# A change to a kernel

A Trainium2 kernel in raw Bass for eight cores. Each change is traced through the code before it is run; then its result is given, and at the end why.

## The inputs

From the reference program:

~~~python
D_MODEL = 2048
BATCH = 2
SEQ = 8192
DEPTH = 1
DEC_BATCH = 128
DEC_SEQ = 4
PAST_LEN = 16384
PAGE_SIZE = 128
HEAD_DIM = 64
N_HEADS = D_MODEL // (2 * HEAD_DIM)
N_KV_HEADS = 4
GROUP = N_HEADS // N_KV_HEADS
ATT_W = N_HEADS * HEAD_DIM
KV_W = N_KV_HEADS * HEAD_DIM
WINDOW = 128
BLOCK = WINDOW
D_CONV = D_MODEL // 2
CONV_W = 31
N_BRANCH = 2
D_FF = 4 * D_MODEL
IN_W = ATT_W + 2 * KV_W + 2 * D_CONV + N_BRANCH * D_MODEL
EPS = 1e-6
NEG = -1e30
ATTN_SCALE = HEAD_DIM ** -0.5
kernel_name = "hybrid_swa_sink_conformer_gated_decode_step"
def setup_inputs(seed: int = 0) -> dict:
    key = jax.random.key(seed)
    ks = jax.random.split(key, 24)
    f32 = jnp.float32
    def nrm(k, shape, scale):
        return jax.random.normal(k, shape, f32) * scale
    return {
        "x_prompt": nrm(ks[0], (BATCH, SEQ, D_MODEL), 1.0),
        "x_sample": nrm(ks[1], (DEC_BATCH, DEC_SEQ, D_MODEL), 1.0),
        "cache_k": nrm(ks[2], (DEPTH, DEC_BATCH, WINDOW, N_KV_HEADS, HEAD_DIM), 1.0),
        "cache_v": nrm(ks[3], (DEPTH, DEC_BATCH, WINDOW, N_KV_HEADS, HEAD_DIM), 1.0),
        "state_conv": nrm(ks[4], (DEPTH, DEC_BATCH, CONV_W - 1, D_CONV), 0.5),
        "norm1_g": 1.0 + nrm(ks[5], (DEPTH, D_MODEL), 0.02),
        "w_in": nrm(ks[6], (DEPTH, D_MODEL, IN_W), D_MODEL ** -0.5),
        "b_gate": nrm(ks[7], (DEPTH, N_BRANCH * D_MODEL), 0.01),
        "sink": nrm(ks[8], (DEPTH, N_HEADS), 0.5),
        "w_attn_o": nrm(ks[9], (DEPTH, ATT_W, D_MODEL), ATT_W ** -0.5),
        "conv_w": nrm(ks[10], (DEPTH, CONV_W, D_CONV), CONV_W ** -0.5),
        "conv_b": nrm(ks[11], (DEPTH, D_CONV), 0.01),
        "cln_g": 1.0 + nrm(ks[12], (DEPTH, D_CONV), 0.02),
        "cln_b": nrm(ks[13], (DEPTH, D_CONV), 0.01),
        "w_conv_o": nrm(ks[14], (DEPTH, D_CONV, D_MODEL), D_CONV ** -0.5),
        "w_out": nrm(ks[15], (DEPTH, D_MODEL, D_MODEL), D_MODEL ** -0.5),
        "norm2_g": 1.0 + nrm(ks[16], (DEPTH, D_MODEL), 0.02),
        "w_up": nrm(ks[17], (DEPTH, D_MODEL, D_FF), D_MODEL ** -0.5),
        "w_down": nrm(ks[18], (DEPTH, D_FF, D_MODEL), D_FF ** -0.5),
        "norm_f_g": 1.0 + nrm(ks[19], (D_MODEL,), 0.02),
    }
~~~

## The kernel

This version passes the check below. Parts that the changes do not touch are left out, as marked.

~~~python
import numpy as np
from contextlib import ExitStack
from dataclasses import dataclass
import concourse.bass as bass
import concourse.mybir as mybir
from concourse.bass_utils import run_bass_kernel_spmd
F32 = mybir.dt.float32
BF16 = mybir.dt.bfloat16
AF = mybir.ActivationFunctionType
ALU = mybir.AluOpType
AX = mybir.AxisListType
D = 2048
DFF = 8192
EPS = 1e-6
NEG = 1e30
SCALE = 0.125
NCORES = 8
NTOK = 2112
GROUPS = [dict(nb=5, b0=0, halo=128, samp=0), dict(nb=6, b0=5, halo=0, samp=0), dict(nb=5, b0=11, halo=0, samp=64)]
TMAX = 768
V_G1, V_G2, V_GF, V_BG, V_CB, V_LG, V_LB, V_SK, V_SS, V_N = 0, 16, 32, 48, 80, 88, 96, 104, 120, 121
class Done:
    def __init__(self, sem, step=1):
        self.sem, self.step, self.n, self.at = sem, step, 0, {}
    def out(self, *key):
        self.n += self.step
        self.at[key] = self.n
        return self.sem, self.step
    def of(self, *key):
        return self, self.at.get(key, 0)
    def all(self):
        return self, self.n
class Counting:
    def wait_ge(self, sem, v):
        return self
    def then_inc(self, sem, v):
        return self
    def matmul(self, **k):
        return self
    def transpose(self, **k):
        return self
    def activation(self, **k):
        return self
    def copy(self, **k):
        return self
    def memset(self, **k):
        return self
    def tensor_copy(self, **k):
        return self
    def tensor_tensor(self, **k):
        return self
    def tensor_scalar(self, **k):
        return self
    def scalar_tensor_tensor(self, **k):
        return self
    def tensor_reduce(self, **k):
        return self
    def copy_predicated(self, **k):
        return self
    def reciprocal(self, **k):
        return self
    def dma_start(self, **k):
        return self
class Engine:
    def __init__(self, e):
        self.e, self.seen = e, {}
    def wait_ge(self, done, v):
        if self.seen.get(id(done), 0) < v:
            self.seen[id(done)] = v
            self.e.wait_ge(done.sem, v)
# ... lines 71 to 89 left out
def build():
    nc = bass.Bass("TRN2", target_bir_lowering=False)
    es = ExitStack()
    with es:
        def din(name, shape, dt=F32):
            return nc.dram_tensor(name, list(shape), dt, kind="ExternalInput").ap()
        def dout(name, shape, dt=F32):
            return nc.dram_tensor(name, list(shape), dt, kind="ExternalOutput").ap()
# ... lines 98 to 107 left out
        vecs = din("vecs", [128, V_N])
# ... lines 109 to 117 left out
        uscr = nc.dram_tensor("uscr", [3, 8, 128, 800], BF16, kind="Internal").ap()
        sscr = nc.dram_tensor("sscr", [8, 128, 560], BF16, kind="Internal").ap()
        def sb(name, shape, dt):
            return es.enter_context(nc.sbuf_tensor(name, list(shape), dt))
        N_ = sb("N", [128, 16 * TMAX], BF16)
        R2 = sb("R2", [128, 16 * TMAX], F32)
        MIX = sb("MIX", [128, 12800], BF16)
        GT = sb("GT", [128, 6400], F32)
        wsl = [sb(f"w{i}", [128, 16, 512], BF16) for i in range(3)]
        TMP = sb("TMP", [128, 2304], F32)
        AT = sb("AT", [128, 4128], BF16)
        PTn = [sb(f"PTn{i}", [128, 128], BF16) for i in range(2)]
        ring = [sb(f"ring{i}", [128, 384], F32) for i in range(2)]
        wd = [sb(f"wd{i}", [128, 32, 32], BF16) for i in range(2)]
        vec = sb("vec", [128, V_N], F32)
# ... lines 133 to 139 left out
        RS = sb("RS", [128, TMAX], F32)
# ... lines 141 to 145 left out
        ps = [es.enter_context(nc.psum_tensor(f"ps{i}", [128, 512], F32)) for i in range(8)]
        psb = [p[:, :].bitcast(BF16) for p in ps]
        def done(name, step=1):
            return Done(es.enter_context(nc.semaphore(name)), step)
        MM, AC, VE, PO = done("pe_sums"), done("act_tiles"), done("dve_tiles"), done("pool_tiles")
# ... lines 151 to 158 left out
        L_X = [done(f"land_X{i}", 16) for i in range(4)]
# ... lines 160 to 163 left out
        r2f = R2[:, :]
# ... lines 165 to 171 left out
        PT = AT[:, 2080:2080 + 2048]
# ... lines 173 to 185 left out
        def mk(g):
            G = Grp()
# ... lines 188 to 209 left out
            def view(nk, c):
                nonlocal o
                v = r2b[:, o:o + nk * c].rearrange("p (k c) -> p k c", c=c)
                o += nk * c
                return v
# ... lines 215 to 245 left out
                G.Kc, G.vca, G.vcb = KcT, vca, vcb
                G.kS = G.kT[:, :, 128 + G.TP:128 + G.TP + 64].rearrange("p k (t q b) -> p k t q b", t=4, q=8)
            G.L = G.TP + 28
            size = (4 * G.L + (2048 if G.SA else 0)) * 2
            G.nX = min(4, 25600 // size)
            G.X, G.XS = [], []
            for i in range(G.nX):
                a = i * size // 2
                G.X.append(mxb[:, a:a + 4 * G.L].rearrange("p (g c) -> p g c", c=G.L))
                G.XS.append(mxb[:, a + 4 * G.L:a + 4 * G.L + 2048].rearrange("p (g r b) -> p g r b", g=4, b=16) if G.SA else None)
            G.nwd = 5 if G.SA else 8
            G.wd = wd + [gtf[:, 3328 + 512 * j + (1536 if G.SA else 0):3840 + 512 * j + (1536 if G.SA else 0)].bitcast(BF16)
                         .rearrange("p (a b) -> p a b", b=32) for j in range(G.nwd - 2)]
# ... lines 259 to 263 left out
        Gs = [mk(g) for g in range(len(GROUPS))]
        def stores_over(G, span):
            if G.g == 0:
                return []
            two = 4 * Gs[G.g - 1].NM
            return [L_y[j] for j in range(8) if span[0] < two * (j + 1) and two * j < span[1]]
        slabs = []
        for G in Gs:
# ... lines 272 to 281 left out
        def put(kind, G=None, **k):
            it = It(kind, G, **k)
            plan.append(it)
            return it
        def take(r, by, *key):
            at[r] = (at.get(r, -1) + 1) % len(rings[r])
            b = rings[r][at[r]]
            old = held.get(b)
            held[b] = (by, key)
            return b, old
        def slab():
            here[0] += 1
            put("slab", i=here[0])
        def dense(kind, G, by, *key, **k):
            b, free = take("d", by, *key)
            it = put(kind, G, i=here[0], b=b, free=free, **k)
            slab_last[here[0]] = (kind, G.g, it.a, it.m, it.c)
            return it
        nst = [0]
        acc = {}
        def stat(it, which):
            key = (it.G.g, which, it.c)
            it.free2 = acc.get(key)
            if it.free2 is None:
                acc[key] = (AC, ("sq0",) + key)
            else:
                it.n = nst[0]
                nst[0] += 1
                acc[key] = (PO, ("acc", it.n))
            G = it.G
            G.summed[which, it.c] = acc[key]
        nring = [0]
        def run(main, side=None, per=1.0):
            credit = 0.0
            for _ in main:
                credit += per
                while side is not None and credit >= 1.0:
                    credit -= 1.0
                    if next(side, "end") == "end":
                        side = None
            return side
        def drain(g):
            if g is not None:
                for _ in g:
                    pass
        def norm_first(G):
            put("xs_load", G)
            for x in range(2):
                b, free = take("d", AC, "rs", G.g, x)
                put("xs_sq", G, c=x, b=b, free=free)
                put("rstd1", G, c=x, b=b)
                for k in range(16):
                    put("xs_row", G, c=x, m=k)
# ... lines 335 to 348 left out
        def norm_apply(G):
            put("xa", G, m=0, a=1)
            put("xa", G, m=1, a=1)
            yield
            for k in range(16):
                put("xa_row", G, m=k)
                if k + 2 < 16:
                    put("xa", G, m=k + 2, a=1)
                yield
        def ua_stage(G, hf):
            slab()
            for m in range(4):
                for c in range(2):
                    dense("ua", G, AC, "ua", G.g, hf, m, c, a=hf, m=m, c=c)
                    yield
        def ub_stage(G, hf):
            slab()
            if hf == 0:
                put("ub0", G)
            for m in range(4):
                for c in range(2):
                    dense("ub", G, AC, "tu", G.g, hf, m, c, a=hf, m=m, c=c, n=nring[0])
                    nring[0] += 1
                    yield
            put("us", G, a=hf)
        def kv_stage(G):
# ... lines 375 to 386 left out
            put("kv1", G)
        def q_stage(G, hf):
            slab()
            for m in range(4):
                for c in range(2):
                    dense("q", G, VE, "q", G.g, hf, m, c, a=hf, m=m, c=c)
                    yield
        def conv_stage(G):
            for ch in range(G.nwd):
                put("wd", G, m=ch)
            yield
            for ch in range(G.nX):
                put("X", G, m=ch)
            yield
            for ch in range(8):
                got = [take("C", AC, "c", G.g, ch, j) for j in range(len(G.segs))]
                put("conv", G, m=ch, bs=tuple(b for b, _ in got), frees=tuple(f for _, f in got))
                if ch + G.nX < 8:
                    put("X", G, m=ch + G.nX)
                if ch + G.nwd < 8:
                    put("wd", G, m=ch + G.nwd)
                put("conv_out", G, m=ch, bs=tuple(b for b, _ in got))
                if ch:
                    put("csum", G, m=ch - 1)
                yield
            put("csum", G, m=7)
            yield
            two = []
            for c in range(2):
                b, free = take("C", AC, "lnM", G.g, c)
                b2, free2 = take("C", VE, "lnV", G.g, c)
                two.append(put("ln_sum", G, c=c, b=b, free=free, b2=b2, free2=free2))
            yield
            for c in range(2):
                put("ln_stat", G, c=c, b=two[c].b, b2=two[c].b2)
            yield
            tiles = [(ch, c) for c in range(2) for ch in range(8)]
            for k in range(16 + 4):
                if k < 16:
                    put("ln_e", G, m=tiles[k][0], c=tiles[k][1], n=k)
                if 0 <= k - 2 < 16:
                    put("ln_r", G, m=tiles[k - 2][0], c=tiles[k - 2][1], n=k - 2)
                if 0 <= k - 4 < 16:
                    put("ln", G, m=tiles[k - 4][0], c=tiles[k - 4][1])
                if k % 2:
                    yield
        def att_stage(G):
            if G.SA:
                put("kc", G)
                put("vs8", G)
            units = []
            for a in range(2):
                if a == 1 and G.SA:
                    units += [("s", p) for p in range(8)]
                units += [("p", i, a) for i in range(G.nb)]
            n = len(units)
            G.nu = n
            G.units = units
            for k in range(n + 3):
                x = units[k] if k < n else None
                if 0 <= k - 2 < n:
                    put("att_n" if units[k - 2][0] == "p" else "smp_n", G, m=k - 2, u=units[k - 2])
                if x and x[0] == "p":
                    b, free = take("S", AC, "cs", G.g, k, 0)
                    b2, free2 = take("S", AC, "cs", G.g, k, 1)
                    fresh = k < 2 or units[k - 1][0] == "s" or units[k - 2][0] == "s" or units[k - 2][2] != x[2]
                    put("att_s1", G, m=k, u=x, b=b, free=free, b2=b2, free2=free2, flag=fresh)
                elif x:
                    b, free = take("S", VE, "sa", G.g, k, 0)
                    b2, free2 = take("S", VE, "sa", G.g, k, 1)
                    put("smp_s", G, m=k, u=x, b=b, free=free, b2=b2, free2=free2)
                if x is None or x[0] == "p":
                    yield
                if x and x[0] == "p":
                    b, free = take("S", VE, "cp", G.g, k, 0)
                    b2, free2 = take("S", VE, "cp", G.g, k, 1)
                    put("att_s0", G, m=k, u=x, b=b, free=free, b2=b2, free2=free2)
                if 0 <= k - 3 < n:
                    y = units[k - 3]
                    if y[0] == "p":
                        flag = k % 2 == 1
                        b, free = take("O", AC if flag else VE, "ya", G.g, y[2], y[1])
                        put("att_v", G, m=k - 3, u=y, b=b, free=free, flag=flag)
                    else:
                        b, free = take("O", VE, "ya", G.g, 0, "s", y[1])
                        put("smp_v", G, m=k - 3, u=y, b=b, free=free)
                if 0 <= k - 2 < n:
                    y = units[k - 2]
                    if y[0] == "p":
                        b, free = take("T", VE, "pt", G.g, k - 2)
                        put("att_t", G, m=k - 2, u=y, b=b, free=free)
                    else:
                        b, free = take("T", AC, "pt", G.g, k - 2)
                        put("smp_t", G, m=k - 2, u=y, b=b, free=free)
                if 0 <= k - 1 < n:
                    put("att_e" if units[k - 1][0] == "p" else "smp_e", G, m=k - 1, u=units[k - 1])
                if k + 1 < n and units[k + 1] == ("s", 0):
                    put("qc", G)
                yield
        def gate_stage(G, cb, which):
            slab()
            for m in range(4):
                for c in range(2):
                    dense("gate", G, AC, "gate", G.g, which, cb, m, c, a=cb * 2 + which, m=m, c=c)
                    yield
        def mix_stage(G, cb, side=None):
            slab()
            if cb == 0:
                for m in range(4):
                    for c in range(2):
                        dense("ao", G, VE, "ao", G.g, cb, m, c, a=cb, m=m, c=c)
                        yield
                drain(side)
                for c in range(2):
                    for m in range(4):
                        dense("co", G, VE, "co", G.g, cb, m, c, a=cb, m=m, c=c)
                        yield
            else:
                for m in range(4):
                    for c in range(2):
                        dense("ao", G, VE, "ao", G.g, cb, m, c, a=cb, m=m, c=c)
                        dense("co", G, VE, "co", G.g, cb, m, c, a=cb, m=m, c=c)
                        yield
        def fin_stat(G, c, which):
            b, free = take("d", AC, "root", G.g, which, c)
            put("root", G, a=which, c=c, b=b, free=free)
        def out_stage(G):
            for m in (0, 1, 2, 3, 12, 13, 14, 15):
                put("xr", G, m=m)
            for cb in (1, 2, 0, 3):
                slab()
                for mm_ in range(4):
                    m = cb * 4 + mm_
                    for c in range(2):
                        stat(dense("out", G, VE, "h", G.g, m, c, m=m, c=c), 0)
                        yield
# ... lines 523 to 560 left out
        def store(G, m, k, c):
            put("y", G, m=m, a=k, c=c, i=ny[0])
            ny[0] += 1
        def fin_rows(G, c, m0, m1):
            for m in range(m0, m1):
                put("fin1", G, m=m, c=c)
                if m % 4 == 3 and (m < 12 or c == 0):
                    store(G, m - 3, 4, c)
                elif m > 11 and m % 2 == 1 and c == 1:
                    store(G, m - 1, 2, c)
        def fin_stage(G):
            for c in range(2):
                fin_stat(G, c, 1)
            yield
            for m in range(16):
                put("fin", G, m=m)
                if m % 2 == 1:
                    store(G, m - 1, 2, -1)
                yield
# ... lines 580 to 582 left out
        for G in Gs:
# ... lines 584 to 588 left out
            run(q_stage(G, 0))
            rings["d"] = list(range(4))
            conv = conv_stage(G)
            next(conv)
            att = att_stage(G)
            na = 4 * G.nb + 6 + (8 if G.SA else 0)
            for st_ in (q_stage(G, 1), ub_stage(G, 0), ua_stage(G, 1), ub_stage(G, 1)):
                att = run(st_, att, na / 32 + 0.001)
                if st_.__name__ == "ua_stage":
                    next(conv)
            drain(att)
            conv = run(gate_stage(G, 0, 0), conv, 1)
            conv = run(gate_stage(G, 0, 1), conv, 1)
            rings["d"] = list(range(8))
            run(mix_stage(G, 0, conv), conv, 1)
            for cb in range(1, 4):
                run(gate_stage(G, cb, 0))
                put("xr", G, m=3 * cb + 1)
# ... lines 607 to 629 left out
        def tensor(e):
            pe = Engine(e)
            def freed(free):
                if free:
                    pe.wait_ge(*free[0].of(*free[1]))
            def landed(it):
                pe.wait_ge(*L_w[it.i % 3].of("slab", it.i))
            def normed(G, kc, lo, n):
                for x, (l0, w) in enumerate(G.th):
                    if l0 < lo + n and lo < l0 + w:
                        pe.wait_ge(*VE.of("nT", G.g, kc, x))
            def from_n(it, out, lo, n, m):
                G, w = it.G, wsl[it.i % 3]
                freed(it.free)
                landed(it)
                for kc in range(16):
                    normed(G, kc, lo, n)
                    ins = e.matmul(out=out, lhsT=w[:, kc, m * 128:(m + 1) * 128], rhs=G.nT[:, kc, lo:lo + n],
                                   start=(kc == 0), stop=(kc == 15))
                ins.then_inc(*MM.out(it.kind, G.g, it.a, it.m, it.c))
            for it in plan:
# ... lines 651 to 681 left out
                    for kc in range(16):
                        normed(G, kc, t0, w)
                        ins = e.matmul(out=ps[it.b][0:w, 0:256], lhsT=G.nT[:, kc, t0:t0 + w],
                                       rhs=wsl[it.i % 3][:, kc, 256:512], start=(kc == 0), stop=(kc == 15))
                    ins.then_inc(*MM.out("v", G.g, 0, it.m, 0))
                elif kind == "conv":
                    i, wi = it.m % G.nX, it.m % G.nwd
                    pe.wait_ge(*L_X[i].of(G.g, it.m))
                    pe.wait_ge(*L_wd[wi].of(G.g, it.m))
                    for j, (c0, n, smp) in enumerate(G.segs):
                        freed(it.frees[j])
                        for s in range(8):
                            for g in range(4):
                                rhs = G.XS[i][:, g, 4 * s:4 * s + 4, :] if smp else G.X[i][:, g, c0 + 4 * s:c0 + 4 * s + n]
                                ins = e.matmul(out=ps[it.bs[j]][32 * g:32 * g + 32, 0:n], lhsT=G.wd[wi][:, g * 8 + s, :],
                                               rhs=rhs, start=(s == 0), stop=(s == 7))
                        ins.then_inc(*MM.out("conv", G.g, it.m, j))
                elif kind == "ln_sum":
                    c0, n = G.ch[it.c]
                    freed(it.free)
                    pe.wait_ge(*VE.of("s1", G.g, 7))
                    e.matmul(out=ps[it.b][:, 0:n], lhsT=onesC[:, :], rhs=G.S1[:, c0:c0 + n], start=True,
                             stop=True).then_inc(*MM.out("lnM", G.g, it.c))
# ... lines 705 to 835 left out
        def scalar(e):
            act = Engine(e)
            act.wait_ge(*L_vec.of("vec"))
            for it in plan:
# ... lines 840 to 888 left out
                elif kind == "k":
# ... lines 890 to 895 left out
                    e.activation(out=G.kT[:, it.m, lo + c0:lo + c0 + n], in_=ps[it.b][:, 0:n],
                                 func=AF.Copy).then_inc(*AC.out("k", G.g, it.m, it.c))
                elif kind == "kv1" and not G.last:
                    act.wait_ge(*AC.of("k", G.g, 1, 1))
                    e.copy(out=ckT[:, :, :], in_=G.kT[:, :, G.TP:G.TP + 128]).then_inc(*AC.out("ckT", G.g))
                    act.wait_ge(*VE.of("v", G.g, G.nb))
                    e.copy(out=cvt[:, :], in_=G.vt[:, G.nb, :]).then_inc(*AC.out("cvt", G.g))
                elif kind == "conv_out":
                    lo, hi = (8 + 2 * it.m) * G.NM, (10 + 2 * it.m) * G.NM
                    for x in range(2):
                        if lo < G.o_u[0] + (x + 1) * 4 * G.UW and G.o_u[0] + x * 4 * G.UW < hi:
                            act.wait_ge(*L_us[x].of(G.g))
                        if G.SA and hi > G.o_ub[0]:
                            act.wait_ge(*L_ss[x].of(G.g))
                    if G.SA:
                        act.wait_ge(*L_vs8.of(G.g))
                    for j, (c0, n, smp) in enumerate(G.segs):
                        act.wait_ge(*MM.of("conv", G.g, it.m, j))
                        e.activation(out=G.c[:, it.m, c0:c0 + n], in_=ps[it.bs[j]][:, 0:n], func=AF.Identity,
                                     bias=vec[:, V_CB + it.m:V_CB + it.m + 1]).then_inc(*AC.out("c", G.g, it.m, j))
                elif kind == "csum":
                    act.wait_ge(*AC.of("c", G.g, it.m, len(G.segs) - 1))
                    if it.m > 1:
                        act.wait_ge(*PO.of("s2", G.g, it.m - 1))
                    e.activation(out=G.S2 if it.m == 0 else G.cq, in_=G.c[:, it.m, :],
                                 func=AF.Square).then_inc(*AC.out("cq", G.g, it.m))
                elif kind == "ln_stat":
                    c0, n = G.ch[it.c]
                    act.wait_ge(*MM.of("lnM", G.g, 0))
                    act.wait_ge(*MM.of("lnM", G.g, it.c))
                    e.activation(out=G.S1[:, c0:c0 + n], in_=ps[it.b][:, 0:n],
                                 func=AF.Copy).then_inc(*AC.out("lnM", G.g, it.c))
                    act.wait_ge(*VE.of("lnV", G.g, it.c))
                    e.activation(out=G.S2[:, c0:c0 + n], in_=G.S2[:, c0:c0 + n], func=AF.Sqrt,
                                 bias=EPS).then_inc(*AC.out("lnR", G.g, it.c))
                elif kind == "ln":
                    c0, n = G.ch[it.c]
                    ch = it.m
                    for by in stores_over(G, G.o_s):
                        act.wait_ge(*by.of("y", G.g - 1))
                    act.wait_ge(*VE.of("r", G.g, ch, it.c))
                    e.activation(out=G.sT[:, ch, c0:c0 + n], in_=G.c[:, ch, c0:c0 + n], func=AF.Silu,
# ... lines 938 to 974 left out
                elif kind == "att_v" and it.flag:
                    _, i, a = it.u
                    act.wait_ge(*MM.of("pv", G.g, it.m))
                    e.activation(out=G.qT[:, a * 4:a * 4 + 4, i * 128:i * 128 + 128],
                                 in_=ps[it.b][:, :].rearrange("p (g q) -> p g q", g=4),
                                 func=AF.Copy).then_inc(*AC.out("ya", G.g, a, i))
                elif kind == "gate":
                    which, cb = it.a % 2, it.a // 2
# ... lines 983 to 985 left out
                    act.wait_ge(*MM.of("gate", G.g, it.a, it.m, it.c))
                    if cb:
                        act.wait_ge(*VE.of("mix", G.g, cb - 1, it.m, it.c))
                    elif which == 0:
                        act.wait_ge(*VE.of("u", G.g, 1, 3, 1))
                    else:
                        act.wait_ge(*MM.of("conv", G.g, 7, len(G.segs) - 1))
                    if which and cb == 0 and G.SA:
                        act.wait_ge(*L_o[2].of("u"))
                        act.wait_ge(*L_o[3].of("kv"))
                    e.activation(out=(G.gB if which else G.tA)[:, it.m, c0:c0 + n], in_=ps[it.b][:, 0:n], func=AF.Tanh,
                                 scale=0.5, bias=hbg[:, jj:jj + 1]).then_inc(*AC.out("gate", G.g, which, cb, it.m, it.c))
                elif kind in ("out", "dn"):
# ... lines 999 to 1002 left out
                    if kind == "out":
                        act.wait_ge(*VE.of("h", G.g, it.m, it.c))
                        e.activation(out=G.n2[:, it.m, c0:c0 + n], in_=hv, func=AF.Copy,
                                     scale=vec[:, V_G2 + it.m:V_G2 + it.m + 1]).then_inc(*AC.out("n2", G.g, it.m, it.c))
                    else:
                        act.wait_ge(*VE.of("hd", G.g, 3, it.m, it.c))
# ... lines 1009 to 1032 left out
        def vector(e):
# ... lines 1034 to 1039 left out
            def norm_row(G, k, x, row):
                lo, n = G.th[x]
                ve.wait_ge(*VE.of("rr", G.g, x))
                e.scalar_tensor_tensor(out=G.nT[:, k, lo:lo + n], in0=row, scalar=vec[:, V_G1 + k:V_G1 + k + 1],
                                       in1=RS[:, lo:lo + n], op0=ALU.mult,
                                       op1=ALU.mult).then_inc(*VE.out("nT", G.g, k, x))
            for it in plan:
# ... lines 1047 to 1082 left out
                elif kind == "kv0":
                    for by in stores_over(G, G.o_kv):
                        ve.wait_ge(*by.of("y", G.g - 1))
                elif kind == "v":
                    t0, w = it.u
# ... lines 1088 to 1092 left out
                elif kind == "q":
                    c0, n = G.ch[it.c]
                    for by in stores_over(G, G.o_q):
                        ve.wait_ge(*by.of("y", G.g - 1))
                    ve.wait_ge(*MM.of("q", G.g, it.a, it.m, it.c))
                    e.tensor_scalar(out=G.qT[:, it.a * 4 + it.m, c0:c0 + n], in0=ps[it.b][:, 0:n], scalar1=-SCALE,
                                    scalar2=None, op0=ALU.mult).then_inc(*VE.out("q", G.g, it.a, it.m, it.c))
                elif kind == "csum" and it.m:
                    ve.wait_ge(*AC.of("c", G.g, it.m, len(G.segs) - 1))
                    if it.m > 1:
                        ve.wait_ge(*VE.of("s1", G.g, it.m - 1))
                    e.tensor_tensor(out=G.S1, in0=G.S1 if it.m > 1 else G.c[:, 0, :], in1=G.c[:, it.m, :],
                                    op=ALU.add).then_inc(*VE.out("s1", G.g, it.m))
                elif kind == "ln_stat":
                    c0, n = G.ch[it.c]
                    q = tf[:, 1536 + 384 * it.c:1536 + 384 * it.c + n]
                    M, R = G.S1[:, c0:c0 + n], G.S2[:, c0:c0 + n]
                    ve.wait_ge(*AC.of("lnM", G.g, it.c))
                    e.tensor_tensor(out=q, in0=M, in1=M, op=ALU.mult).then_inc(*VE.out("lnq", G.g, it.c))
                    ve.wait_ge(*VE.of("lnq", G.g, it.c))
                    ve.wait_ge(*MM.of("lnV", G.g, 1))
# ... lines 1114 to 1261 left out
        def gpsimd(e):
            po = Engine(e)
            def load(j):
                if j >= 3:
                    po.wait_ge(*MM.of(*slab_last[j - 3]))
                e.dma_start(out=wsl[j % 3][:, :, :], in_=w_all[slabs[j]]).then_inc(*L_w[j % 3].out("slab", j))
            for it in plan:
# ... lines 1269 to 1284 left out
                elif kind == "xa_sq" and it.m:
                    po.wait_ge(*AC.of("xsq", G.g, it.m))
                    po.wait_ge(*PO.of("xadd", G.g, it.m - 1))
                    e.tensor_tensor(out=RS[:, 0:G.T], in0=RS[:, 0:G.T], in1=G.row[it.m % 2],
                                    op=ALU.add).then_inc(*PO.out("xadd", G.g, it.m))
                elif kind == "ub0" and G.SA:
                    for by in stores_over(G, G.o_ub):
                        po.wait_ge(*by.of("y", G.g - 1))
                    e.dma_start(out=G.ub[:, :, 0:31, :], in_=stf[:, :, :, :]).then_inc(*L_ub.out(G.g))
                elif kind == "kc":
                    for by in stores_over(G, G.o_s):
                        po.wait_ge(*by.of("y", G.g - 1))
                    po.wait_ge(*MM.of("dn", G.g - 1, 2, 15, 1))
                    e.dma_start(out=G.Kc, in_=kcf[:, :, :, :]).then_inc(*L_kc.out(G.g))
                    e.dma_start(out=G.vca, in_=cv[0:6].rearrange("b w c -> w b c")).then_inc(*L_vc.out(G.g))
                    e.dma_start(out=G.vcb, in_=cv[6:16].rearrange("b w c -> w b c")).then_inc(*L_vc.out(G.g))
                elif kind == "wd":
                    wi = it.m % G.nwd
                    if it.m >= G.nwd:
                        po.wait_ge(*MM.of("conv", G.g, it.m - G.nwd, len(G.segs) - 1))
                    elif wi < 2 and G.g:
                        po.wait_ge(*MM.of("conv", G.g - 1, 7, len(Gs[G.g - 1].segs) - 1))
                    elif G.g:
                        po.wait_ge(*MM.of("dn", G.g - 1, 3, 15, 1))
                    else:
                        po.wait_ge(*VE.of("nT", 0, 15, 1))
                    e.dma_start(out=G.wd[wi][:, :, :], in_=wdx[it.m]).then_inc(*L_wd[wi].out(G.g, it.m))
                elif kind == "csum" and it.m:
                    po.wait_ge(*AC.of("cq", G.g, it.m))
                    if it.m > 1:
                        po.wait_ge(*PO.of("s2", G.g, it.m - 1))
                    e.tensor_tensor(out=G.S2, in0=G.S2, in1=G.cq, op=ALU.add).then_inc(*PO.out("s2", G.g, it.m))
                elif kind == "ln_e" and it.n % 2 == 0:
                    c0, n = G.ch[it.c]
                    cc = G.c[:, it.m, c0:c0 + n]
                    po.wait_ge(*AC.of("lnM", G.g, it.c))
                    e.tensor_tensor(out=cc, in0=cc, in1=G.S1[:, c0:c0 + n],
                                    op=ALU.subtract).then_inc(*PO.out("e", G.g, it.m, it.c))
                elif kind == "att_s1" and it.flag:
                    if it.m >= 2:
                        po.wait_ge(*AC.of("ex", G.g, it.m - 2))
                    elif G.g:
                        po.wait_ge(*VE.of("fin", G.g - 1, 15, 1))
                    po.wait_ge(*VE.of("cst"))
                    for hh in range(2):
                        kv = 2 * it.u[2] + hh
# ... lines 1331 to 1339 left out
                elif (kind == "out" or kind == "dn" and it.a == 3) and it.free2:
                    c0, n = G.ch[it.c]
                    q = 1536 + 384 * (it.n % 2)
                    S = G.S[:, c0:c0 + n]
                    po.wait_ge(*it.free2[0].of(*it.free2[1]))
                    po.wait_ge(*AC.of("sq", it.n))
                    e.tensor_tensor(out=S, in0=S, in1=tf[:, q:q + n], op=ALU.add).then_inc(*PO.out("acc", it.n))
        def sync(e):
            sp = Engine(e)
            e.dma_start(out=vec[:, :], in_=vecs[:, :]).then_inc(*L_vec.out("vec"))
            for it in plan:
# ... lines 1351 to 1358 left out
                elif kind == "xa":
                    lo = G.off + 128
                    if it.a == 0 and it.m < 2:
                        sp.wait_ge(*MM.of("pv", G.g - 1, Gs[G.g - 1].nu - 1))
                        if G.g > 1:
                            sp.wait_ge(*VE.of("nT", G.g - 1, 14 + it.m, 1))
                    elif it.a == 0:
                        sp.wait_ge(*(AC.of("xsq", G.g, 0) if it.m == 2 else PO.of("xadd", G.g, it.m - 2)))
                    elif it.m < 2:
                        sp.wait_ge(*PO.of("xadd", G.g, 14 + it.m))
                    else:
                        sp.wait_ge(*VE.of("nT", G.g, it.m - 2, 1))
                    e.dma_start(out=G.row[it.m % 2], in_=xm[it.m, :, lo:lo + G.T]).then_inc(*L_xa[it.m % 2].out(G.g, it.a, it.m))
                elif kind == "us":
                    hs = slice(it.a * 4, it.a * 4 + 4)
                    sp.wait_ge(*VE.of("u", G.g, it.a, 3, 1))
                    if not G.HL:
                        sp.wait_ge(*AC.of("u0", G.g))
                    e.dma_start(out=uscr[G.g, hs, :, 0:G.UW].rearrange("k p c -> p k c"),
                                in_=G.uT[:, hs, :]).then_inc(*L_us[it.a].out(G.g))
                    if G.SA:
                        sp.wait_ge(*L_ub.of(G.g))
                        e.dma_start(out=sscr[hs].rearrange("k p c -> p k c"),
                                    in_=G.ub[:, hs, :, :].rearrange("p k r b -> p k (r b)")).then_inc(*L_ss[it.a].out(G.g))
                        if it.a == 1:
                            e.dma_start(out=u_o[:, :, :], in_=ut).then_inc(*L_o[2].out("u"))
                elif kind == "kv1" and G.SA:
                    sp.wait_ge(*AC.of("kst", 1))
                    sp.wait_ge(*VE.of("vst", G.nb + 1))
                    e.dma_start(out=k_o[:, :, :], in_=kst).then_inc(*L_o[3].out("k"))
                    e.dma_start(out=v_o[:, :], in_=vst).then_inc(*L_o[3].out("v"))
                    e.dma_start(out=vs_o[:, :], in_=vst2[0:64, :]).then_inc(*L_o[3].out("kv"))
                elif kind == "X":
                    ch, i = it.m, it.m % G.nX
                    if ch >= G.nX:
                        sp.wait_ge(*MM.of("conv", G.g, ch - G.nX, len(G.segs) - 1))
                    elif G.g:
                        sp.wait_ge(*MM.of("dn", G.g - 1, 2, 15, 1))
                    else:
                        sp.wait_ge(*VE.of("nT", 0, 15, 1))
                    sp.wait_ge(*L_us[ch // 4].of(G.g))
                    if G.SA:
                        sp.wait_ge(*L_ss[ch // 4].of(G.g))
                    for tap in range(4):
                        e.dma_start(out=G.X[i][32 * tap:32 * tap + 32, :, :],
# ... lines 1404 to 1441 left out
        for G in Gs:
            def quad(x, j, bufs=(mxf, gtf)):
                o = (x * 2 + j % 2) * 1536
                return bufs[j // 2][:, o:o + 1536]
            G.quad = quad
        assert Gs[0].T == 768
        for G in Gs:
            G.ya_by = {}
        for it in plan:
# ... lines 1451 to 1456 left out
        for by in every:
# ... lines 1458 to 1460 left out
            def _(e):
                tensor(e)
            @block.scalar
            def _(e):
                scalar(e)
            @block.vector
            def _(e):
                vector(e)
            @block.gpsimd
            def _(e):
                gpsimd(e)
            @block.sync
            def _(e):
                sync(e)
    return nc
def _prep_inputs(x_prompt, x_sample, cache_k, cache_v, state_conv, norm1_g, w_in, b_gate, sink,
# ... lines 1477 to 1481 left out
    vecs = np.zeros((128, V_N), np.float32)
    vecs[:, V_G1:V_G1 + 16] = fm(norm1_g[0], 16)
    vecs[:, V_G2:V_G2 + 16] = fm(norm2_g[0], 16)
    vecs[:, V_GF:V_GF + 16] = fm(norm_f_g, 16)
    vecs[:, V_BG:V_BG + 32] = fm(b_gate[0], 32)
    vecs[:, V_CB:V_CB + 8] = fm(conv_b[0], 8)
    vecs[:, V_LG:V_LG + 8] = fm(cln_g[0], 8)
    vecs[:, V_LB:V_LB + 8] = fm(cln_b[0], 8)
    sk = f(sink)[0]
    vecs[:, V_SK:V_SK + 16] = np.broadcast_to(sk[None, :], (128, 16))
    vecs[:, V_SS] = np.repeat(sk.reshape(2, 2, 4).transpose(1, 0, 2).reshape(16), 8)
    cwp = np.zeros((32, 1024), np.float32)
    cwp[1:32] = f(conv_w)[0]
    cwp = cwp.reshape(8, 4, 8, 4, 32)
    wdx = np.zeros((8, 4, 32, 4, 8, 32), np.float32)
    for co in range(32):
# ... lines 1498 to 1577 left out
~~~

## The check

Each version is built for the chip and then run in the instruction-level simulator with its race detector on. The run must end, and the outputs must be finite and agree with the reference within bounds. A version can fail by a data race, a semaphore race, a deadlock, NaN or inf, wrong values, a read of memory that it has not written, or a refusal by the build. The simulator fills memory that was never written with NaN and refuses most reads of bytes that still belong to an earlier tile.

## Change 1, to the kernel above

~~~diff
--- before.py
+++ after.py
@@ -18,7 +18,7 @@
 NTOK = 2112
 GROUPS = [dict(nb=5, b0=0, halo=128, samp=0), dict(nb=6, b0=5, halo=0, samp=0), dict(nb=5, b0=11, halo=0, samp=64)]
 TMAX = 768
-V_G1, V_G2, V_GF, V_BG, V_CB, V_LG, V_LB, V_SK, V_SS, V_N = 0, 16, 32, 48, 80, 88, 96, 104, 120, 121
+V_G1, V_G2, V_GF, V_BG, V_CB, V_LG, V_LB, V_SK, V_SS, V_CW, V_N = 0, 16, 32, 48, 80, 88, 96, 104, 120, 121, 183
 class Done:
     def __init__(self, sem, step=1):
         self.sem, self.step, self.n, self.at = sem, step, 0, {}
@@ -249,6 +249,10 @@
             size = (4 * G.L + (2048 if G.SA else 0)) * 2
             G.nX = min(4, 25600 // size)
             G.X, G.XS = [], []
+            G.dc = [] if G.SA else [2, 3]
+            G.pc = list(range(8)) if G.SA else [0, 1, 5, 6, 7, 4]
+            G.co = G.pc + G.dc
+            G.dacc = [r2f[:, G.o_s[0] // 2 + j * G.TP:G.o_s[0] // 2 + (j + 1) * G.TP] for j in range(len(G.dc))]
             for i in range(G.nX):
                 a = i * size // 2
                 G.X.append(mxb[:, a:a + 4 * G.L].rearrange("p (g c) -> p g c", c=G.L))
@@ -320,6 +324,14 @@
                     if next(side, "end") == "end":
                         side = None
             return side
+        def beside(main, side, per):
+            credit = 0.0
+            for _ in main:
+                credit += per
+                while side is not None and credit >= 1.0:
+                    credit -= 1.0
+                    next(side, None)
+                yield
         def drain(g):
             if g is not None:
                 for _ in g:
@@ -392,24 +404,33 @@
                     dense("q", G, VE, "q", G.g, hf, m, c, a=hf, m=m, c=c)
                     yield
         def conv_stage(G):
-            for ch in range(G.nwd):
-                put("wd", G, m=ch)
+            def weights(p):
+                if p < len(G.pc):
+                    put("wd", G, m=G.pc[p], n=p)
+            def inputs(p):
+                if p < len(G.pc):
+                    put("X", G, m=G.pc[p], n=p)
+            for p in range(G.nwd):
+                weights(p)
             yield
-            for ch in range(G.nX):
-                put("X", G, m=ch)
+            for p in range(2):
+                inputs(p)
             yield
-            for ch in range(8):
-                got = [take("C", AC, "c", G.g, ch, j) for j in range(len(G.segs))]
-                put("conv", G, m=ch, bs=tuple(b for b, _ in got), frees=tuple(f for _, f in got))
-                if ch + G.nX < 8:
-                    put("X", G, m=ch + G.nX)
-                if ch + G.nwd < 8:
-                    put("wd", G, m=ch + G.nwd)
-                put("conv_out", G, m=ch, bs=tuple(b for b, _ in got))
-                if ch:
-                    put("csum", G, m=ch - 1)
+            for p in range(2, G.nX):
+                inputs(p)
+            for p, ch in enumerate(G.co):
+                if ch in G.dc:
+                    put("conv_out", G, m=ch)
+                else:
+                    got = [take("C", AC, "c", G.g, ch, j) for j in range(len(G.segs))]
+                    put("conv", G, m=ch, n=p, bs=tuple(b for b, _ in got), frees=tuple(f for _, f in got))
+                    inputs(p + G.nX)
+                    weights(p + G.nwd)
+                    put("conv_out", G, m=ch, bs=tuple(b for b, _ in got))
+                if p:
+                    put("csum", G, m=G.co[p - 1], n=p - 1)
                 yield
-            put("csum", G, m=7)
+            put("csum", G, m=G.co[7], n=7)
             yield
             two = []
             for c in range(2):
@@ -429,6 +450,11 @@
                 if 0 <= k - 4 < 16:
                     put("ln", G, m=tiles[k - 4][0], c=tiles[k - 4][1])
                 if k % 2:
+                    yield
+        def tap_stage(G):
+            for k in range(31):
+                for j in range(2):
+                    put("tap", G, m=k, n=j)
                     yield
         def att_stage(G):
             if G.SA:
@@ -592,12 +618,16 @@
             next(conv)
             att = att_stage(G)
             na = 4 * G.nb + 6 + (8 if G.SA else 0)
-            for st_ in (q_stage(G, 1), ub_stage(G, 0), ua_stage(G, 1), ub_stage(G, 1)):
+            taps = tap_stage(G) if G.dc else None
+            for st_ in (q_stage(G, 1), ub_stage(G, 0)):
                 att = run(st_, att, na / 32 + 0.001)
+            for st_ in (ua_stage(G, 1), ub_stage(G, 1)):
+                att = run(beside(st_, taps, 1.5), att, na / 32 + 0.001)
                 if st_.__name__ == "ua_stage":
                     next(conv)
             drain(att)
-            conv = run(gate_stage(G, 0, 0), conv, 1)
+            conv = run(beside(gate_stage(G, 0, 0), taps, 6), conv, 1)
+            drain(taps)
             conv = run(gate_stage(G, 0, 1), conv, 1)
             rings["d"] = list(range(8))
             run(mix_stage(G, 0, conv), conv, 1)
@@ -685,7 +715,7 @@
                                        rhs=wsl[it.i % 3][:, kc, 256:512], start=(kc == 0), stop=(kc == 15))
                     ins.then_inc(*MM.out("v", G.g, 0, it.m, 0))
                 elif kind == "conv":
-                    i, wi = it.m % G.nX, it.m % G.nwd
+                    i, wi = it.n % G.nX, it.n % G.nwd
                     pe.wait_ge(*L_X[i].of(G.g, it.m))
                     pe.wait_ge(*L_wd[wi].of(G.g, it.m))
                     for j, (c0, n, smp) in enumerate(G.segs):
@@ -909,16 +939,23 @@
                             act.wait_ge(*L_ss[x].of(G.g))
                     if G.SA:
                         act.wait_ge(*L_vs8.of(G.g))
+                    if G.dc and lo < G.o_u[0] + 4 * G.UW and G.o_u[0] + 2 * G.UW < hi or it.m in G.dc:
+                        act.wait_ge(*VE.of("tap", G.g, 1, 30))
                     for j, (c0, n, smp) in enumerate(G.segs):
-                        act.wait_ge(*MM.of("conv", G.g, it.m, j))
-                        e.activation(out=G.c[:, it.m, c0:c0 + n], in_=ps[it.bs[j]][:, 0:n], func=AF.Identity,
+                        if it.m in G.dc:
+                            act.wait_ge(*VE.of("tap", G.g, G.dc.index(it.m), 30))
+                            sums = G.dacc[G.dc.index(it.m)][:, c0:c0 + n]
+                        else:
+                            act.wait_ge(*MM.of("conv", G.g, it.m, j))
+                            sums = ps[it.bs[j]][:, 0:n]
+                        e.activation(out=G.c[:, it.m, c0:c0 + n], in_=sums, func=AF.Identity,
                                      bias=vec[:, V_CB + it.m:V_CB + it.m + 1]).then_inc(*AC.out("c", G.g, it.m, j))
                 elif kind == "csum":
                     act.wait_ge(*AC.of("c", G.g, it.m, len(G.segs) - 1))
-                    if it.m > 1:
-                        act.wait_ge(*PO.of("s2", G.g, it.m - 1))
-                    e.activation(out=G.S2 if it.m == 0 else G.cq, in_=G.c[:, it.m, :],
-                                 func=AF.Square).then_inc(*AC.out("cq", G.g, it.m))
+                    if it.n > 1:
+                        act.wait_ge(*PO.of("s2", G.g, it.n - 1))
+                    e.activation(out=G.S2 if it.n == 0 else G.cq, in_=G.c[:, it.m, :],
+                                 func=AF.Square).then_inc(*AC.out("cq", G.g, it.n))
                 elif kind == "ln_stat":
                     c0, n = G.ch[it.c]
                     act.wait_ge(*MM.of("lnM", G.g, 0))
@@ -989,7 +1026,7 @@
                     elif which == 0:
                         act.wait_ge(*VE.of("u", G.g, 1, 3, 1))
                     else:
-                        act.wait_ge(*MM.of("conv", G.g, 7, len(G.segs) - 1))
+                        act.wait_ge(*MM.of("conv", G.g, G.pc[-1], len(G.segs) - 1))
                     if which and cb == 0 and G.SA:
                         act.wait_ge(*L_o[2].of("u"))
                         act.wait_ge(*L_o[3].of("kv"))
@@ -1097,12 +1134,27 @@
                     ve.wait_ge(*MM.of("q", G.g, it.a, it.m, it.c))
                     e.tensor_scalar(out=G.qT[:, it.a * 4 + it.m, c0:c0 + n], in0=ps[it.b][:, 0:n], scalar1=-SCALE,
                                     scalar2=None, op0=ALU.mult).then_inc(*VE.out("q", G.g, it.a, it.m, it.c))
-                elif kind == "csum" and it.m:
+                elif kind == "tap":
+                    acc, u = G.dacc[it.n], G.uT[:, G.dc[it.n], it.m + 2:it.m + 2 + G.TP]
+                    w = vec[:, V_CW + 31 * it.n + it.m:V_CW + 31 * it.n + it.m + 1]
+                    if it.m == 0:
+                        for by in stores_over(G, G.o_s):
+                            ve.wait_ge(*by.of("y", G.g - 1))
+                        if not G.HL:
+                            ve.wait_ge(*AC.of("u0", G.g))
+                        ve.wait_ge(*VE.of("u", G.g, 0, G.dc[it.n], 1))
+                        e.tensor_scalar(out=acc, in0=u, scalar1=w, scalar2=None,
+                                        op0=ALU.mult).then_inc(*VE.out("tap", G.g, it.n, 0))
+                    else:
+                        ve.wait_ge(*VE.of("tap", G.g, it.n, it.m - 1))
+                        e.scalar_tensor_tensor(out=acc, in0=u, scalar=w, in1=acc, op0=ALU.mult,
+                                               op1=ALU.add).then_inc(*VE.out("tap", G.g, it.n, it.m))
+                elif kind == "csum" and it.n:
                     ve.wait_ge(*AC.of("c", G.g, it.m, len(G.segs) - 1))
-                    if it.m > 1:
-                        ve.wait_ge(*VE.of("s1", G.g, it.m - 1))
-                    e.tensor_tensor(out=G.S1, in0=G.S1 if it.m > 1 else G.c[:, 0, :], in1=G.c[:, it.m, :],
-                                    op=ALU.add).then_inc(*VE.out("s1", G.g, it.m))
+                    if it.n > 1:
+                        ve.wait_ge(*VE.of("s1", G.g, it.n - 1))
+                    e.tensor_tensor(out=G.S1, in0=G.S1 if it.n > 1 else G.c[:, G.co[0], :], in1=G.c[:, it.m, :],
+                                    op=ALU.add).then_inc(*VE.out("s1", G.g, it.n))
                 elif kind == "ln_stat":
                     c0, n = G.ch[it.c]
                     q = tf[:, 1536 + 384 * it.c:1536 + 384 * it.c + n]
@@ -1299,21 +1351,21 @@
                     e.dma_start(out=G.vca, in_=cv[0:6].rearrange("b w c -> w b c")).then_inc(*L_vc.out(G.g))
                     e.dma_start(out=G.vcb, in_=cv[6:16].rearrange("b w c -> w b c")).then_inc(*L_vc.out(G.g))
                 elif kind == "wd":
-                    wi = it.m % G.nwd
-                    if it.m >= G.nwd:
-                        po.wait_ge(*MM.of("conv", G.g, it.m - G.nwd, len(G.segs) - 1))
+                    wi = it.n % G.nwd
+                    if it.n >= G.nwd:
+                        po.wait_ge(*MM.of("conv", G.g, G.pc[it.n - G.nwd], len(G.segs) - 1))
                     elif wi < 2 and G.g:
-                        po.wait_ge(*MM.of("conv", G.g - 1, 7, len(Gs[G.g - 1].segs) - 1))
+                        po.wait_ge(*MM.of("conv", G.g - 1, Gs[G.g - 1].pc[-1], len(Gs[G.g - 1].segs) - 1))
                     elif G.g:
                         po.wait_ge(*MM.of("dn", G.g - 1, 3, 15, 1))
                     else:
                         po.wait_ge(*VE.of("nT", 0, 15, 1))
                     e.dma_start(out=G.wd[wi][:, :, :], in_=wdx[it.m]).then_inc(*L_wd[wi].out(G.g, it.m))
-                elif kind == "csum" and it.m:
-                    po.wait_ge(*AC.of("cq", G.g, it.m))
-                    if it.m > 1:
-                        po.wait_ge(*PO.of("s2", G.g, it.m - 1))
-                    e.tensor_tensor(out=G.S2, in0=G.S2, in1=G.cq, op=ALU.add).then_inc(*PO.out("s2", G.g, it.m))
+                elif kind == "csum" and it.n:
+                    po.wait_ge(*AC.of("cq", G.g, it.n))
+                    if it.n > 1:
+                        po.wait_ge(*PO.of("s2", G.g, it.n - 1))
+                    e.tensor_tensor(out=G.S2, in0=G.S2, in1=G.cq, op=ALU.add).then_inc(*PO.out("s2", G.g, it.n))
                 elif kind == "ln_e" and it.n % 2 == 0:
                     c0, n = G.ch[it.c]
                     cc = G.c[:, it.m, c0:c0 + n]
@@ -1370,8 +1422,8 @@
                         sp.wait_ge(*VE.of("nT", G.g, it.m - 2, 1))
                     e.dma_start(out=G.row[it.m % 2], in_=xm[it.m, :, lo:lo + G.T]).then_inc(*L_xa[it.m % 2].out(G.g, it.a, it.m))
                 elif kind == "us":
-                    hs = slice(it.a * 4, it.a * 4 + 4)
-                    sp.wait_ge(*VE.of("u", G.g, it.a, 3, 1))
+                    hs = slice(it.a * 4, it.a * 4 + (2 if G.dc and it.a == 0 else 4))
+                    sp.wait_ge(*VE.of("u", G.g, it.a, hs.stop - 4 * it.a - 1, 1))
                     if not G.HL:
                         sp.wait_ge(*AC.of("u0", G.g))
                     e.dma_start(out=uscr[G.g, hs, :, 0:G.UW].rearrange("k p c -> p k c"),
@@ -1389,9 +1441,9 @@
                     e.dma_start(out=v_o[:, :], in_=vst).then_inc(*L_o[3].out("v"))
                     e.dma_start(out=vs_o[:, :], in_=vst2[0:64, :]).then_inc(*L_o[3].out("kv"))
                 elif kind == "X":
-                    ch, i = it.m, it.m % G.nX
-                    if ch >= G.nX:
-                        sp.wait_ge(*MM.of("conv", G.g, ch - G.nX, len(G.segs) - 1))
+                    ch, i = it.m, it.n % G.nX
+                    if it.n >= G.nX:
+                        sp.wait_ge(*MM.of("conv", G.g, G.pc[it.n - G.nX], len(G.segs) - 1))
                     elif G.g:
                         sp.wait_ge(*MM.of("dn", G.g - 1, 2, 15, 1))
                     else:
@@ -1487,6 +1539,8 @@
     vecs[:, V_CB:V_CB + 8] = fm(conv_b[0], 8)
     vecs[:, V_LG:V_LG + 8] = fm(cln_g[0], 8)
     vecs[:, V_LB:V_LB + 8] = fm(cln_b[0], 8)
+    for j in range(2):
+        vecs[:, V_CW + 31 * j:V_CW + 31 * j + 31] = f(conv_w)[0][:, 256 + 128 * j:384 + 128 * j].T
     sk = f(sink)[0]
     vecs[:, V_SK:V_SK + 16] = np.broadcast_to(sk[None, :], (128, 16))
     vecs[:, V_SS] = np.repeat(sk.reshape(2, 2, 4).transpose(1, 0, 2).reshape(16), 8)
~~~

### Trace

1. Hunks in order.
 - `V_CW` = 121 and `V_N` = 183: `vec` and `vecs` grow by 62 columns.
 - `mk`: `G.dc` = [2,3] for groups 0 and 1 and [] for group 2; `G.pc`, `G.co`; `G.dacc`, two F32 rows of `TP` at `G.o_s`.
 - `beside`, a paced interleaver.
 - `conv_stage` works by position `p` (now `n`) and channel `m`; two `X` loads early, the rest later.
 - `tap_stage`, 62 items; the schedule puts them beside ua(1), ub(1) and gate(0,0).
 - PE `conv` takes slots from `it.n`.
 - ACT `conv_out` reads `dacc` for channels 2 and 3 and waits on `tap`; `csum` is keyed by `n`; gate waits on `pc[-1]`.
 - Vector `tap`, `csum`; Pool `wd`, `csum`; sync `us` (2 channels) and `X`.
 - `_prep_inputs` fills the tap weights.

2. `vec`. It grows by 62·4 = 248 bytes per partition. The printed tensors total 203,036 bytes with this growth, of about 208 KiB (212,992). Some allocations are left out, so the total cannot be formed. `norm_row` already takes scalars from `vec` on the same engine, after the left-out opening lines of `vector`. The new columns arrive in the one DMA that fills `vec`, before those uses.

3. Where is `dacc`? `conv_out` gives row m of `G.c` the bf16 units (8+2m)·NM to (10+2m)·NM, so `c` fills 8NM to 24NM. `ln` writes `G.sT` while `G.c` rows are still to be read, and `qT` holds ya for the `ao` product, so sT has to lie outside both. In R2 (24,576 units) that leaves 24NM upward; for group 1, 18432 to 24576, exactly 8·768. `dacc` needs 2·TP F32 = 4·TP units, half of sT. The offset itself is in left-out lines.

4. Who else holds those bytes before `ln`? The previous group's `y` stores are waited for by `stores_over(G, G.o_s)` at `it.m == 0`. For group 0, Vector waits on `VE.of("u", ...)`, whose count is above every earlier `nT` count, so the normalisation reads are finished. `Kc` at `o_s` is loaded only in group 2, which has no `dc`. Later, `ln` writes sT after waiting on `r`, which follows `lnM`, which follows `s1` 7, which needs the ACT reads of `dacc` to have counted as `c`.

5. Can the earlier `y` wait hang Vector? Taps come after the eight q(1) items, beside which attention already runs. Pool's first `att_s1` waits `VE.of("fin", G.g - 1, 15, 1)`, and attention items on Vector depend on that. Row 15 therefore already precedes attention in Vector order, and `store` follows it directly in the plan. No cycle.

6. Tap operands. `acc` is F32 SBUF, `u` bf16 SBUF, `w` an F32 [128,1]; all start at partition 0, so no mixed-quadrant pair. Output and `in1` coincide exactly. The Trainium skill's VectorE page says the drain does not make same-engine read-after-write safe; `ve.wait_ge(*VE.of("tap", G.g, it.n, it.m - 1))` gives the needed semaphore. Tap 0 waits for `u` chunk 1 (chunk 0 has a lower count) and for `u0` where there is no halo.

7. Is `it.m + 2` the right shift? The last slice ends at 32+TP. `uscr` has 800 columns = 768+32, so a 32-column lead fits. Then tap 30 reads column n+32, the current token. The PE path has 32 taps with `cwp[1:32]`, reaching tap+4s = 31; with L = TP+28 a source offset of 1 ends at 1+3+TP+28 = TP+32. Both agree under that lead. The `X` source slice and `UW` are left out, so this rests on consistent sizes.

8. Weights: `cwp.reshape(8, 4, 8, 4, 32)` orders channels as ch·128+32g+co. PE writes partition 32g+co. The slice `256 + 128 * j` to `384 + 128 * j`, transposed, gives channel 2 for j=0 and 3 for j=1, with 31 columns. This matches `G.dc`.

9. Pacing. ua(1): 8 yields × 1.5 = 12 taps; ub(1) another 12; total 24. gate(0,0) adds 6 before each `conv` step: 30, 36, 42, 48, 54, 60, then 62 at item 7. Item i is followed by p = i−1, so p=6 (channel 2) comes after all 62 taps. `next(side, None)` tolerates exhaustion.

10. Could a convolution output before p=6 wait on tap 30 and lock with Vector `csum`? Suppose `conv_out` at p waits for the last tap. Vector's `csum` for p is put in step p+1 and waits for that `c`. For p=5 it is put in step 6, after gate item 7 has placed the last two taps; for p<5 it would precede taps still to be placed, and the engines would lock. So only channel 4 (p=5) may overlap uT channels 2 and 3.

11. Overlap by numbers. Taking qT, vt, kT, uT in order: group 0 gives o_u = 5120+1536+1536 = 8192 and UW = 672, so channels 2–3 occupy 9536 to 10880. Rows of `c`: 3 is 8960–10240, 4 is 10240–11520, row 1 ends at 7680 and row 5 begins at 11520. Group 1: o_u = 6144+1792+1792 = 9728, UW = 800, giving 11328–12928; row 3 is 10752–12288, row 4 is 12288–13824, row 1 ends at 9216. In both, only rows 3 and 4 meet it, and `pc` puts 4 last. The layout lines are left out, but the margins are over 640 units on each side.

12. At p=5, ACT waits on `tap` 1,30. Vector's remaining path is `csum` n=4 (channel 7, already out on ACT) and two taps. It closes. Tap (1,30) is the last Vector tap issued, so its count covers channel 2 as well.

13. `us(0)` now stores channels 0 and 1 and waits `u(0,1,1)`; index `hs.stop - 4*it.a - 1` is 1, or 3 for a=1 and for group 2. `X` loads only `pc`: channels 0,1 need `L_us[0]`; 5,6,7,4 need `L_us[1]`. The X loads for p=2,3 are put after `us(1)`, so sync cannot block ahead of its own store. Group 2: nX = 25600//9440 = 2, so the late range is empty.

14. Slots. Groups 0/1: nX = 4; p=4 reuses slot 0 after conv of `pc[0]`. nwd = 8 with six weights, no reuse. Group 2: nwd = 5, p=5 waits on `pc[0]`. Across groups, `wi < 2` waits on the previous `pc[-1]`, its last convolution. Keys stay (g, m) on both sides of `L_wd` and in the wait on `L_X`.

15. `csum`. n=1 on Vector reads `c[co[0]]` and the second channel; the AC count for the second covers the first. S2/cq reuse waits `s2` n−1. `ln_sum` waits `s1` 7, which is now the last position, so it includes channels 2 and 3. Gate which=1 waits on channel 4 or 7, each the last PE convolution.

16. Weighing. No printed line yields a failure. The riskiest new access is the write of `c` row 4 over uT channels that taps still read; `act.wait_ge(*VE.of("tap", G.g, 1, 30))` orders it, and the pacing in step 9 keeps that wait from locking. Residual risk sits in the left-out layout (`o_u`, `o_s`, `UW`). A pass is expected.

Verdict before the run: it passes the check (chance of passing: 75 in 100).

### Result

The version passed the check. It also gave the right result on a Trainium2 chip.

## Why change 1 passed

A near version deadlocked:

~~~text
DeadlockException: Deadlock detected!
simulate(): machine quiescent with 5 timeline(s) still parked — deadlock:
  Core 0: SP waits for an instruction of its own.
  Core 0: SP is stuck at I-34992 (EventSemaphore, just before kernel.py:1453): stored_u1 (Sem120) is 0 and must be >= 16. SP I-35002 (DMACopy, kernel.py:1427) would add 16, but comes 10 instructions after this wait, on the same engine; 2 more instructions would add to it.
[cut]
~~~

From that version to this one:

~~~diff
--- before.py
+++ after.py
@@ -414,7 +414,9 @@
                 weights(p)
             yield
-            for p in range(G.nX):
+            for p in range(2):
                 inputs(p)
             yield
+            for p in range(2, G.nX):
+                inputs(p)
             for p, ch in enumerate(G.co):
                 if ch in G.dc:
~~~

The easiest place to break was the new load order on SP. `G.pc` is `[0, 1, 5, 6, 7, 4]` in groups 0 and 1, so positions 2 and 3 are now channels 5 and 6. Their `X` items run `sp.wait_ge(*L_us[ch // 4].of(G.g))` with index 1, the store that `us` issues for `it.a == 1`, also on SP.

The plan resumes `conv` once after `ua_stage(G, 1)`, and `ub_stage(G, 1)` puts that `us` only at its end. An early load of channel 5 would therefore make SP wait for a store it has yet to issue. The near version put all `G.nX` = 4 loads there. Its message names this directly: SP waits for `stored_u1` to reach 16, and SP I-35002, which would add 16, stands 10 instructions later on the same engine.

This version loads only `for p in range(2):` at that point, channels 0 and 1, which need `L_us[0]`. `for p in range(2, G.nX):` runs at the next resumption, beside the first gate stage, after the store is queued. Group 2 has `nX` = 2, so its second range is empty.

Before the change the first four loads were channels 0 to 3, all with `ch // 4` = 0. The rule comes from the code and the message: an engine cannot pass a wait whose increment follows it in its own stream.

The trace in hindsight. Step 13 decided it: "X loads for p=2,3 are put after `us(1)`" is the very line that the near version lacked.

Step 11 is false in "the margins are over 640 units on each side": in group 0 the upper margin is 11520 − 10880 = 640 exactly.

Steps 3, 4, 7 and 11 rested on left-out layout (`o_s`, `o_u`, `UW`, the `X` source slice). The check found no fault there in simulation, and the chip run gave the right result. The lock in step 10 for a wait at p<5 is not run.

To carry over. When a change reorders the channels that an engine loads, check for each load that the store it waits for, if issued by the same engine, stands earlier in that engine's order.
